# A change to a kernel

A Trainium2 kernel in raw Bass. Each change is traced through the code before it is run; then its result is given, and at the end why.

## The inputs

From the reference program:

~~~python
D_MODEL = 1024
BATCH = 1
SEQ = 1024
DEPTH = 2
CHUNK = 64
Q_BLOCK = 128
RMS_EPS = 1e-6
N_BUCKETS = 32
MAX_DISTANCE = 128
A_HEADS = 4
A_HEAD_DIM = 64
A_V_DIM = 2 * A_HEAD_DIM
A_WIDTH = A_HEADS * A_V_DIM
B_HEADS = 8
B_HEAD_DIM = 64
B_WIDTH = B_HEADS * B_HEAD_DIM
IDX_HEADS = 8
IDX_DIM = 64
TOPK_MAX = 256
BIAS_HEADS = A_HEADS + B_HEADS
L0_WIDTH = A_WIDTH + B_WIDTH
L0_SIZES = (A_HEADS * 2 * A_HEAD_DIM, A_HEADS * 2 * A_HEAD_DIM, A_WIDTH,
            B_WIDTH, B_HEAD_DIM, B_HEAD_DIM,
            IDX_HEADS * IDX_DIM, IDX_DIM, IDX_HEADS,
            L0_WIDTH)
L0_COLS = sum(L0_SIZES)
C_HEADS = 16
C_NOPE = 64
C_ROPE = 32
C_V = 64
Q_LORA = 384
KV_LORA = 256
C_WIDTH = C_HEADS * C_V
ROPE_THETA = 10000.0
L1_SIZES = (Q_LORA, KV_LORA, C_ROPE, C_WIDTH)
L1_COLS = sum(L1_SIZES)
N_EVEN = (DEPTH + 1) // 2
N_ODD = DEPTH // 2
DEPTH_2 = 1
HEAD_DIM = 64
MIX_WIDTH = D_MODEL
ATTN_WIDTH = MIX_WIDTH // 2
FOURIER_WIDTH = MIX_WIDTH - ATTN_WIDTH
Q_PER_KV = 4
def setup_inputs(seed=0):
    out = dict(first_inputs(seed))
    for name, value in second_inputs(seed + 1).items():
        if name != "x":
            out[name + "_2"] = value
    return out
def setup_inputs(seed=0):
    import zlib
    import numpy as np
    out = dict(_drawn_inputs(seed))
    spreads = {}
    factors = {'e_norm': 3.543,
     'e_lam_k1': 5.14,
     'e_lam_q2': 5.408,
     'e_subln': 7.591,
     'o_norm': 8.0,
     'o_q_norm': 8.0,
     'o_kv_norm': 8.0,
     'final_norm': 2.769,
     'rel_bias_2': 4.604,
     'b_ada_2': 3.554,
     'norm_mix_g_2': 8.0,
     'norm_ffn_g_2': 8.0,
     'b_fourier_2': 8.0,
     'q_norm_g_2': 8.0,
     'k_norm_g_2': 8.0,
     'sink_2': 8.0}
    for name, (base, spread) in spreads.items():
        noise = np.random.default_rng([zlib.crc32(name.encode()), seed]).standard_normal(out[name].shape)
        drawn = base * np.exp(spread * noise) if base else spread * noise
        out[name] = __import__('jax').numpy.asarray(drawn.astype(out[name].dtype))
    for name, factor in factors.items():
        out[name] = (out[name] * factor).astype(out[name].dtype)
    return out
~~~

## The kernel

This version passes the check below. Parts that the changes do not touch are left out, as marked.

~~~python
import math
from contextlib import ExitStack
import numpy as np
import concourse.bass as bass
from concourse import mybir
F32 = mybir.dt.float32
F32R = mybir.dt.float32r
I32 = mybir.dt.int32
U32 = mybir.dt.uint32
ALU = mybir.AluOpType
ACT = mybir.ActivationFunctionType
AX = mybir.AxisListType
P = 128
SEQ = 1024
D = 1024
NB = SEQ // P
KD = D // P
# ... lines 18 to 31 left out
class Core:
    def __init__(self, nc, ctx):
        self.nc, self.ctx = nc, ctx
        self.scope = ctx
        self.taken = []
    def sb(self, name, shape, dtype=F32):
        return self.scope.enter_context(self.nc.sbuf_tensor(name, shape, dtype))
    def sem(self, name):
        self.taken.append(self.nc.alloc_semaphore(name=name))
# ... lines 41 to 49 left out
class Chain:
    def __init__(self, core, name):
        self.sem, self.n, self.eng = core.sem(name), 0, None
# ... lines 53 to 58 left out
def rows(ap):
    return ap.rearrange("(k p) n -> p k n", p=P)
def tables_stage(k, a, t):
    nc = k.nc
    with ExitStack() as scope:
# ... lines 64 to 79 left out
        block = scope.enter_context(nc.Block())
# ... lines 81 to 103 left out
        def _(e):
# ... lines 105 to 113 left out
            for i in range(2):
                nc.vector.tensor_tensor_reduce(out=lamp[:, i, :], in0=lamv[:, 2 * i, :], in1=lamv[:, 2 * i + 1, :],
                                               scale=1.0, scalar=0.0, op0=ALU.mult, op1=ALU.add,
# ... lines 117 to 120 left out
def norm_stage(k, tag, t, src, gain, hT, ndim=D, keep=None, mod=None, copy_d=None):
    nc = k.nc
    kc = ndim // P
    with ExitStack() as scope:
        k.scope = scope
        from_dram = keep is None
# ... lines 127 to 136 left out
        per = min(4, kc)
        parts = [(c, min(per, kc - c)) for c in range(0, kc, per)]
        NG = len(parts)
        block = scope.enter_context(nc.Block())
        @block.sync
        def _(sp):
# ... lines 143 to 146 left out
            if copy_d is not None:
# ... lines 148 to 163 left out
        def _(e):
# ... lines 165 to 170 left out
            if mod is not None:
                link(nc.vector.scalar_tensor_tensor(gcol[:], mod[0], 1.0, gcol[:], ALU.add, ALU.mult))
            def move(b):
                for i, (c, n) in enumerate(parts):
# ... lines 175 to 177 left out
                    last = nc.vector.tensor_tensor(
                        dst, t.ps[:, g % 4, 0:n * P].rearrange("p (c n) -> p c n", n=P),
                        gcol[:, c:c + n].unsqueeze(2).broadcast_to([P, n, P]), ALU.mult)
                    if mod is not None:
                        link(last)
                        last = nc.vector.tensor_tensor(dst, dst, mod[1][:, c:c + n].unsqueeze(2).broadcast_to([P, n, P]), ALU.add)
# ... lines 184 to 201 left out
class Strip:
    def __init__(self, kind, n, loads, put):
        self.kind, self.n, self.loads, self.put = kind, n, loads, put
        self.groups = n // P * 2 if kind == "T" else NB
class Projection:
    def __init__(self, k, tag, t, hT, kc, strips, wbuf, banks):
        self.k, self.t, self.hT, self.kc, self.strips, self.w, self.banks = k, t, hT, kc, strips, wbuf, banks
        self.w_in = k.sems(f"{tag}_win", 2)
        self.made = k.sem(f"{tag}_made")
        self.put = k.sem(f"{tag}_put")
        self.first = [sum(s.groups for s in strips[:i]) for i in range(len(strips) + 1)]
        self.loaded = []
        seen = [0, 0]
        for i, s in enumerate(strips):
            seen[i % 2] += 16 * len(s.loads)
            self.loaded.append(seen[i % 2])
    def sp(self, e):
        for i, s in enumerate(self.strips):
            if i >= 2:
                e.wait_ge(self.made, self.first[i - 1])
            for c, ap in s.loads:
                e.dma_start(self.w[i % 2][:, :, c:c + ap.shape[1]], rows(ap)).then_inc(self.w_in[i % 2], 16)
    def pe(self, e):
        nc, hT = self.k.nc, self.hT
        for i, s in enumerate(self.strips):
            e.wait_ge(self.w_in[i % 2], self.loaded[i])
            w = self.w[i % 2]
            for j in range(s.groups):
                g = self.first[i] + j
# ... lines 231 to 243 left out
    def act(self, e):
        for i, s in enumerate(self.strips):
            for j in range(s.groups):
                g = self.first[i] + j
                e.wait_ge(self.made, g + 1)
                s.put(e, j, self.t.ps[:, self.banks[g % len(self.banks)], 0:512 if s.kind == "T" else s.n]).then_inc(self.put, 1)
def put_T(nc, dst, c0=0):
    def put(e, j, ps):
        return nc.scalar.activation(dst[:, c0 + j // 2, (j % 2) * 512:(j % 2 + 1) * 512], ps, ACT.Copy)
    return put
def put_K(nc, dst, c0=0, c1=None):
    def put(e, j, ps):
        return nc.scalar.activation(dst[:, j, c0:c1], ps, ACT.Copy)
    return put
def put_padded(nc, dst):
    def put(e, j, ps):
        s = slice((j % 2) * 512, (j % 2 + 1) * 512)
        nc.scalar.activation(dst[0:64, 0, s], ps[0:64, :], ACT.Copy)
        return nc.scalar.activation(dst[64:128, 1, s], ps[64:128, :], ACT.Copy)
    return put
class GateSpill:
    def __init__(self, k, tag, gate_d):
        self.nc = k.nc
        self.tile = [k.sb(f"{tag}_g{i}", [P, 512]) for i in range(2)]
        self.ready = k.sem(f"{tag}_gready")
        self.stored = k.sems(f"{tag}_gst", 2)
        self.gate_d = gate_d
# ... lines 271 to 276 left out
            e.wait_ge(self.ready, n + 1)
            return self.nc.scalar.nop()
        return put
    def pool(self, e):
        for n in range(2 * NB):
            strip, j = n // NB, n % NB
            e.wait_ge(self.ready, n + 1)
            e.dma_start(self.gate_d[j * P:(j + 1) * P, strip * 512:(strip + 1) * 512],
                        self.tile[n % 2][:]).then_inc(self.stored[n % 2], 16)
        for i in range(2):
            e.wait_ge(self.stored[i], 16 * NB)
class Map:
    def __init__(self, lhsT, rhs, width, adds, sink=None, stage=None):
        self.lhsT, self.rhs, self.width, self.adds, self.sink, self.stage = lhsT, rhs, width, adds, sink, stage
class Unit:
    def __init__(self, block, maps, values, out, last, after=None):
        self.block, self.maps, self.values, self.out, self.last, self.after = block, maps, values, out, last, after
# ... lines 294 to 300 stand in the diff
        for u, unit in enumerate(units):
            self.vfirst.append(n)
            n += len(unit.maps)
            two += len(unit.maps) == 2
            self.joins.append(two)
            self.unit_of += [u] * len(unit.maps)
        self.width = max(u.maps[0].width for u in units)
        sb, sem = k.sb, k.sem
        self.p = [sb(f"{tag}_p{i}", [P, self.width]) for i in range(4)]
        self.pT = [sb(f"{tag}_pT{i}", [P, 4 * P]) for i in range(2)]
        self.mixT = sb(f"{tag}_mixT", [P, turns, P])
        self.stat = sb(f"{tag}_stat", [P, 6, 8])
        self.y = [sb(f"{tag}_y{i}", [P, D]) for i in range(2)]
        self.qk = sem(f"{tag}_scores")
        self.mx = sem(f"{tag}_max")
        self.pr = sem(f"{tag}_probs")
        self.ready = sem(f"{tag}_joined")
        self.tr = sem(f"{tag}_turned")
        self.trm = sem(f"{tag}_turned_moved")
        self.av = sem(f"{tag}_summed")
        self.ov = sem(f"{tag}_out_moved")
        self.mixed = sem(f"{tag}_mixed")
        self.ft = sem(f"{tag}_end_made")
        self.fm = sem(f"{tag}_end_moved")
        self.yr = sem(f"{tag}_y_done")
# ... lines 326 to 332 stand in the diff
            g += len(u.groups)
        self.gfirst.append(g)
        self.nturn = (turns + 3) // 4
        self.nend = self.nturn + 2
    def S(self, v):
        return self.t.ps[:, 2 * (v % 2):2 * (v % 2) + 2, :].rearrange("p b n -> p (b n)")
    def pe_scores(self, e, u, only=None):
        nc = self.k.nc
        for i, m in enumerate(self.units[u].maps):
            if only is not None and i != only:
                continue
            v = self.vfirst[u] + i
            if self.q_ready:
                self.q_ready(e, u, v)
            if v >= 2:
                e.wait_ge(self.pr, v - 1)
            S = self.S(v)
# ... lines 350 to 353 left out
    def pe_turn(self, e, u):
        nc, unit, v = self.k.nc, self.units[u], self.vfirst[u]
# ... lines 356 to 359 left out
        for i, (c, n) in enumerate(unit.groups):
            g = self.gfirst[u] + i
            if g >= 2:
                e.wait_ge(self.trm, g - 1)
            for j in range(n):
                last = nc.tensor.transpose(self.t.ps[:, 4 + g % 2, j * P:(j + 1) * P],
                                           self.p[v % 4][:, (c + j) * P:(c + j + 1) * P], self.t.ident[:])
            last.then_inc(self.tr, 1)
    def pe_sum(self, e, u):
        nc, unit = self.k.nc, self.units[u]
        if u:
            e.wait_ge(self.ov, u)
        O = self.t.ps[:, 6, 0:unit.out.shape[1]]
        for i, (c, n) in enumerate(unit.groups):
            g = self.gfirst[u] + i
            e.wait_ge(self.trm, g + 1)
            for j in range(n):
# ... lines 377 to 423 stand in the diff
                    e.wait_ge(self.tr, g + 1)
                    if g >= 2:
                        e.wait_ge(self.av, g - 1)
                    nc.scalar.activation(self.pT[g % 2][:, 0:n * P], t.ps[:, 4 + g % 2, 0:n * P],
                                         ACT.Copy).then_inc(self.trm, 1)
            if nxt is not None:
                for i, m in enumerate(self.units[nxt].maps):
                    v = self.vfirst[nxt] + i
                    s = slice(v % 8, v % 8 + 1)
                    e.wait_ge(self.mx, v + 1)
                    if v >= 4:
                        e.wait_ge(self.tr, self.gfirst[self.unit_of[v - 4] + 1])
                    if m.sink is not None:
                        nc.scalar.activation(self.stat[:, 4, s], m.sink, ACT.Exp, bias=self.stat[:, 1, s])
# ... lines 438 to 456 stand in the diff
        def scores(u, only):
            for i, m in enumerate(self.units[u].maps):
                if i != only:
                    continue
                v = self.vfirst[u] + i
                s = slice(v % 8, v % 8 + 1)
                e.wait_ge(self.qk, v + 1)
                S, top, far = self.S(v), st[:, 0, s], None
                def add_max(c, tile):
                    part = S[:, c:c + tile.shape[1]]
                    return nc.vector.tensor_tensor_reduce(out=part, in0=part, in1=tile, scale=1.0, scalar=-3.0e38,
                                                          op0=ALU.add, op1=ALU.max, accum_out=top)
                if m.adds[0][1] is None:
                    c = m.adds[0][0]
                    link(nc.vector.memset(S[0:CHUNK, c:c + CHUNK], NEG))
                    link(nc.vector.reduce_max(top, S[:, 0:m.width], AX.X))
                elif len(m.adds) == 2:
# ... lines 474 to 476 left out
                else:
                    if m.adds[0][0]:
                        far = st[:, 4, s]
                        link.note(nc.vector.reduce_max(far, S[:, 0:m.adds[0][0]], AX.X))
                    link(add_max(*m.adds[0]))
                if far is not None:
                    nc.vector.tensor_scalar(st[:, 1, s], top, far, -self.scale, ALU.max, ALU.mult).then_inc(self.mx, 1)
                elif m.sink is not None:
                    link(nc.vector.tensor_scalar(top, top, self.scale, m.sink, ALU.mult, ALU.max))
                    nc.vector.tensor_scalar(st[:, 1, s], top, -1.0, None, ALU.mult).then_inc(self.mx, 1)
                else:
                    nc.vector.tensor_scalar(st[:, 1, s], top, -self.scale, None, ALU.mult).then_inc(self.mx, 1)
        def join(u):
            v, two = self.vfirst[u], len(self.units[u].maps) == 2
            s = slice(v % 8, v % 8 + 1)
            e.wait_ge(self.pr, v + len(self.units[u].maps))
            if two:
# ... lines 494 to 496 left out
                w = self.units[u].maps[0].width
# ... lines 498 to 500 left out
            elif self.units[u].maps[0].sink is not None:
                link(nc.vector.tensor_tensor(st[:, 2, s], st[:, 2, s], st[:, 4, s], ALU.add))
            link(nc.vector.reciprocal(st[:, 5, u % 8:u % 8 + 1], st[:, 2, s]))
        def out(u):
            e.wait_ge(self.av, self.gfirst[u + 1])
            dv = self.units[u].out.shape[1]
            nc.vector.tensor_scalar(self.units[u].out, self.t.ps[:, 6, 0:dv],
                                    st[:, 5, u % 8:u % 8 + 1], None, ALU.mult).then_inc(self.ov, 1)
            if self.units[u].after:
                e.wait_ge(self.ov, u + 1)
                self.units[u].after(e)
            if self.units[u].last and self.mix_end:
                e.wait_ge(self.ov, u + 1)
                self.mix_end(e, self.units[u].block)
        for far, nxt, cur, _ in self.steps():
            two = nxt is not None and len(self.units[nxt].maps) == 2
            if two:
                join(nxt)
            if far is not None:
                scores(far, 0)
            if nxt is not None and not two:
                join(nxt)
            if cur is not None:
                b = self.units[cur].block
                if b >= 2 and self.units[cur - 1].last:
                    e.wait_ge(self.fm, (b - 1) * self.nend)
                out(cur)
            if far is not None and len(self.units[far].maps) == 2:
                scores(far, 1)
    def pool(self, e, b):
        e.wait_ge(self.fm, (b + 1) * self.nend)
        self.add_end(e, b, self.y[b % 2]).then_inc(self.yr, 1)
        e.wait_ge(self.yr, b + 1)
    def store(self, e, b, dst):
        e.wait_ge(self.yr, b + 1)
        e.dma_start(dst[b * P:(b + 1) * P, :], self.y[b % 2][:]).then_inc(self.yst[b % 2], 16)
    def stored(self, e):
        for i in range(2):
            e.wait_ge(self.yst[i], 16 * (NB // 2))
def offset_bias(tensor_ap, heads, first, n):
    return bass.AP(tensor_ap.tensor, heads[0] * P * REL_LEN + REL_ZERO - first,
# ... lines 542 to 549 left out
def layer0(k, a, t):
    nc = k.nc
    with ExitStack() as persist:
# ... lines 553 to 560 left out
        with ExitStack() as proj:
            k.scope = proj
            hT = k.sb("l0_hT", [P, KD, SEQ])
            norm_stage(k, "n0", t, a["x"][0], a["e_norm"][0], hT)
            layer0_project(k, a, t, proj, hT, qaT, kaT, va, qbT, kbz, vw, sel)
        layer0_attend(k, a, t, qaT, kaT, va, qbT, kbz, vw, sel)
def layer0_project(k, a, t, scope, hT, qaT, kaT, va, qbT, kbz, vw, sel):
    nc = k.nc
    k.scope = scope
    w = [k.sb(f"l0_w{i}", [P, KD, 512]) for i in range(2)]
# ... lines 571 to 575 left out
    early = Projection(k, "l0e", t, hT, KD, [
# ... lines 577 to 581 left out
        block = s.enter_context(nc.Block())
# ... lines 583 to 599 left out
    late = Projection(k, "l0l", t, hT, KD, [
# ... lines 601 to 612 left out
        block = s.enter_context(nc.Block())
# ... lines 614 to 664 left out
def layer0_attend(k, a, t, qaT, kaT, va, qbT, kbz, vw, sel):
    nc = k.nc
    with ExitStack() as scope:
        k.scope = scope
        bias = k.sb("l0_bias", [P, 12, 2 * P])
        wo = k.sb("l0_wo", [P, KD, D])
# ... lines 671 to 677 left out
        w_in, b_in, biased = k.sem("l0_wo_in"), k.sem("l0_bias_in"), k.sem("l0_bias_ready")
# ... lines 679 to 684 left out
        units = []
        for b in range(NB):
# ... lines 687 to 689 left out
            for h in range(A_HEADS):
                maps = [Map(qz[h % 2][m][:], kaT[:, h, 0:w], w, [near(h, b)]) for m in range(2)]
                units.append(Unit(b, maps, lambda c, h=h: va[:, c, h * A_V:(h + 1) * A_V],
                                  mix[:, h * A_V:(h + 1) * A_V], False,
                                  lambda e, b=b, h=h: after_a(e, b, h)))
            for h in range(B_HEADS):
                adds = [near(A_HEADS + h, b)]
                if b in SEL_AT:
                    adds.append((0, sel[:, SEL_AT[b]:SEL_AT[b] + w]))
                c0 = A_HEADS * A_V + h * B_DIM
                units.append(Unit(b, [Map(qbT[:, h // 2, q], kbz[:, h % 2, 0:w], w, adds)],
# ... lines 701 to 703 left out
        def q_ready(e, u, v):
# ... lines 705 to 708 left out
        def squares(e, b, h):
            part = t.mix[b % 2][:, h * A_V:(h + 1) * A_V]
            at.link(nc.vector.tensor_tensor_reduce(out=sq[:], in0=part, in1=part, scale=1.0, scalar=0.0,
                                                   op0=ALU.mult, op1=ALU.add, accum_out=ms[:, 0, h:h + 1]))
        def norm_a(e, b):
# ... lines 714 to 722 left out
            if b == 0:
                e.wait_ge(w_in, 32)
                link(V.tensor_scalar(subln[:], subln[:], 1.0 - LAM_INIT, None, ALU.mult))
            for h in range(A_HEADS):
                part = t.mix[b % 2][:, h * A_V:(h + 1) * A_V]
                last = V.scalar_tensor_tensor(part, part, y[:, h:h + 1], subln[:], ALU.mult, ALU.mult)
            last.then_inc(normed, 1)
        def after_a(e, b, h):
            squares(e, b, h)
            if h == A_HEADS - 1:
                norm_a(e, b)
        def gate_mix(e, b):
            e.wait_ge(g_in, 16 * (b + 1))
            e.wait_ge(normed, b + 1)
            e.wait_ge(at.ov, len(units) // NB * (b + 1))
            mix = t.mix[b % 2]
            nc.gpsimd.tensor_tensor(mix[:], mix[:], G[:], ALU.mult).then_inc(at.mixed, 1)
            e.wait_ge(at.mixed, b + 1)
        def add_end(e, b, y):
# ... lines 742 to 748 stand in the diff
            e.dma_start(bias[:, :, :], offset_bias(t.rel1_d, range(12), P, 2 * P)).then_inc(b_in, 16)
            e.dma_start(subln[:], a["e_subln"].broadcast_to([P, A_V])).then_inc(w_in, 16)
            e.dma_start(wo[:], rows(a["e_w_o"][0])).then_inc(w_in, 16)
            for b in range(NB):
                if b:
                    e.wait_ge(at.mixed, b)
                e.dma_start(G[:], t.gate_d[b * P:(b + 1) * P, :]).then_inc(g_in, 16)
                if b >= 2:
                    e.wait_ge(at.yr, b - 1)
                e.dma_start(xb[b % 2][:], a["x"][0][b * P:(b + 1) * P, :]).then_inc(x_in[b % 2], 16)
                if b:
                    at.store(e, b - 1, t.x1_d)
            at.store(e, NB - 1, t.x1_d)
            at.stored(e)
        @block.tensor
        def _(e):
            at.pe(e)
# ... lines 766 to 773 left out
            at.dve(e)
        @block.gpsimd
        def _(e):
            for i in range(2):
                for m in range(2):
                    nc.gpsimd.memset(qz[i][m][64 * (1 - m):64 * (1 - m) + 64, :], 0.0).then_inc(zeroed, 1)
            e.wait_ge(zeroed, 4)
            def stage(b, h):
                for m in range(2):
                    n = 2 * (A_HEADS * b + h) + m
                    if n >= 4:
                        e.wait_ge(at.qk, staged_map(n - 4) + 1)
                    nc.gpsimd.tensor_copy(qz[h % 2][m][64 * m:64 * m + 64, :],
                                          qaT[64 * m:64 * m + 64, h, b * P:(b + 1) * P]).then_inc(staged, 1)
                e.wait_ge(staged, n + 1)
            for b in range(NB):
                for h in range(A_HEADS):
# ... lines 791 to 797 stand in the diff
    nc = k.nc
    with ExitStack() as persist:
        k.scope = persist
        kT = k.sb("l1_kT", [C_DIM, C_HEADS, SEQ])
        v = k.sb("l1_v", [P, NB, C_HEADS * C_V])
        with ExitStack() as latents:
            k.scope = latents
            lat = k.sb("l1_lat", [P, NB, Q_LORA + KV_LORA + C_ROPE])
            with ExitStack() as proj:
                k.scope = proj
                hT = k.sb("l1_hT", [P, KD, SEQ])
                norm_stage(k, "n1", t, t.x1_d, a["o_norm"][0], hT)
                layer1_project(k, a, t, proj, hT, lat)
            k.scope = latents
            qlT = k.sb("l1_qlT", [P, Q_LORA // P, SEQ])
            klT = k.sb("l1_klT", [P, KV_LORA // P, SEQ])
            norm_stage(k, "nq", t, None, a["o_q_norm"][0], qlT, Q_LORA, lat[:, :, 0:Q_LORA])
# ... lines 815 to 817 left out
def layer1_project(k, a, t, scope, hT, lat):
    nc = k.nc
    k.scope = scope
    w = [k.sb(f"l1_w{i}", [P, KD, 512]) for i in range(2)]
# ... lines 822 to 824 left out
    pr = Projection(k, "l1", t, hT, KD, [
# ... lines 826 to 831 left out
        block = s.enter_context(nc.Block())
# ... lines 833 to 844 left out
def layer1_heads(k, a, t, lat, qlT, klT, kT, v):
    nc, ps = k.nc, t.ps
    HALF = C_ROPE // 2
    KQ, KK = Q_LORA // P, KV_LORA // P
    with ExitStack() as scope:
# ... lines 850 to 865 left out
        block = scope.enter_context(nc.Block())
        @block.sync
        def _(e):
# ... lines 869 to 874 left out
            e.dma_start(wq[:], rows(a["o_w_uq"][0])).then_inc(wq_in, 16)
# ... lines 876 to 881 left out
        def _(e):
# ... lines 883 to 904 left out
            def project(b):
                for i in range(NQ):
                    group(lambda c: qlT[:, c, b * P:(b + 1) * P], lambda c: wq[:, c, i * 512:(i + 1) * 512], KQ, 512)
            project(0)
            for b in range(NB):
                if b + 1 < NB:
                    project(b + 1)
# ... lines 912 to 923 left out
        def _(e):
            g = 0
            for i in range(NK):
                h, half = i // 2 * 2, slice(i % 2 * 512, i % 2 * 512 + 512)
                e.wait_ge(made, g + 1)
                nc.scalar.activation(kT[0:C_NOPE, h, half], ps[0:64, g % 4, :], ACT.Copy)
                nc.scalar.activation(kT[0:C_NOPE, h + 1, half], ps[64:128, g % 4, :], ACT.Copy).then_inc(moved, 1)
                g += 1
            for i in range(NV):
                e.wait_ge(made, g + 1)
                nc.scalar.activation(v[:, i // 2, i % 2 * 512:i % 2 * 512 + 512], ps[:, g % 4, :], ACT.Copy).then_inc(moved, 1)
                g += 1
            def project(b):
# ... lines 937 to 939 left out
                for i in range(NQ):
                    e.wait_ge(made, g + 1)
                    nc.scalar.activation(qtok[b % 2][:].rearrange("p h n -> p (h n)")[:, i * 512:(i + 1) * 512],
                                         ps[:, g % 4, :], ACT.Copy).then_inc(moved, 1)
                    g += 1
            project(0)
            for b in range(NB):
                if b + 1 < NB:
                    project(b + 1)
                if b >= 2:
                    e.wait_ge(stored[b % 2], 16 * (b // 2))
                for i in range(4):
                    e.wait_ge(qturn, 4 * b + i + 1)
                    nc.scalar.activation(qT[b % 2][:, 4 * i:4 * i + 4, :].rearrange("p h n -> p (h n)"),
                                         ps[0:C_DIM, 4 + i, :], ACT.Copy).then_inc(qmoved, 1)
# ... lines 955 to 979 left out
class Modulation:
    PARTS = 16
    def __init__(self, k, a, t):
        self.nc, self.t, self.W = k.nc, t, a["w_ada_2"][0]
        self.n = 6 * D // self.PARTS
        self.steps = self.PARTS * KD // 2
        self.w = [k.sb(f"ada_w{i}", [P, 2, self.n]) for i in range(2)]
        self.acc = k.sb("ada_acc", [P, self.n])
        self.c = k.sb("ada_c", [P, KD])
        self.c_dram = a["c_2"][0]
        self.c_in, self.silu, self.w_in = k.sem("ada_c_in"), k.sem("ada_silu"), k.sems("ada_in", 2)
        self.done, self.out, self.ops = k.sem("ada_done"), k.sem("ada_out"), 0
# ... lines 992 to 994 left out
    def load(self, e, i):
        part, c = i // 4, i % 4 * 2
        e.dma_start(self.w[i % 2][:], rows(self.W[c * P:(c + 2) * P, part * self.n:(part + 1) * self.n])).then_inc(self.w_in[i % 2], 16)
# ... lines 998 to 1002 left out
    def step(self, e, i):
        pool, part = self.nc.gpsimd, i // 4
        def op(ins):
            self.ops += 1
            ins.then_inc(self.done, 1)
            e.wait_ge(self.done, self.ops)
        e.wait_ge(self.w_in[i % 2], 16 * (i // 2 + 1))
        for j in range(2):
            c = i % 4 * 2 + j
            dst = self.w[i % 2][:, j, :] if c else self.acc[:]
            if c == 0 and part:
                e.wait_ge(self.out, 16 * part)
            op(pool.tensor_tensor(dst, self.w[i % 2][:, j, :], self.c[:, c:c + 1].broadcast_to([P, self.n]), ALU.mult))
            if c:
                op(pool.tensor_tensor(self.acc[:], self.acc[:], dst, ALU.add))
        if i + 2 < self.steps:
            self.load(e, i + 2)
        if i % 4 == 3:
            e.dma_start(self.t.ada_d[:, part * self.n:(part + 1) * self.n], self.acc[:]).then_inc(self.out, 16)
def layer1_attend(k, a, t, kT, v):
    nc = k.nc
    with ExitStack() as scope:
        k.scope = scope
        wo = k.sb("l1_wo", [P, KD, D])
# ... lines 1027 to 1030 left out
        w_in, g_in = k.sem("l1_wo_in"), k.sem("l1_g_in")
        ada = Modulation(k, a, t)
        x_in, q_in = k.sems("l1_x_in", 2), k.sems("l1_q_in", 2)
        units = []
        for b in range(NB):
            w = (b + 1) * P
            for h in range(C_HEADS):
                units.append(Unit(b, [Map(qT[b % 2][:, h, :], kT[:, h, 0:w], w, [(w - CHUNK, None)])],
                                  lambda c, h=h: v[:, c, h * C_V:(h + 1) * C_V],
                                  t.mix[b % 2][:, h * C_V:(h + 1) * C_V], h == C_HEADS - 1))
        def q_ready(e, u, v):
            if u % C_HEADS == 0:
                b = u // C_HEADS
                e.wait_ge(q_in[b % 2], 16 * (b // 2 + 1))
        def mix_end(e, b):
            e.wait_ge(g_in, 16 * (b + 1))
            nc.vector.tensor_tensor(t.mix[b % 2][:], t.mix[b % 2][:], G[:], ALU.mult).then_inc(at.mixed, 1)
        def add_end(e, b, y):
            if b == 0:
                e.wait_ge(w_in, 16)
# ... lines 1051 to 1072 stand in the diff
            at.stored(e)
        @block.tensor
        def _(e):
            e.wait_ge(w_in, 16)
            at.pe(e)
        @block.scalar
        def _(e):
            ada.act(e)
            at.act(e)
        @block.vector
        def _(e):
            at.dve(e)
# ... lines 1085 to 1096 stand in the diff
    nc, ps = k.nc, t.ps
    NM = 6 * KD
    with ExitStack() as scope:
        k.scope = scope
        part = k.sb("mod_part", [P, NM * P])
        ones = k.sb("mod_ones", [P, 1])
        b_row = k.sb("mod_b", [NM, P])
        m_row = k.sb("mod_rows", [NM, P])
        b_col = k.sb("mod_bcol", [P, NM])
        p_in, b_in, one, made, turned, added, out = (k.sem(f"mod_{n}") for n in ("in", "b_in", "one", "made", "turned", "added", "out"))
        block = scope.enter_context(nc.Block())
        @block.sync
        def _(e):
            e.dma_start(part[:], t.ada_d).then_inc(p_in, 16)
            e.dma_start(b_row[:], a["b_ada_2"][0].rearrange("(j p) -> j p", p=P)).then_inc(b_in, 16)
            e.wait_ge(added, 3)
            e.dma_start(t.mod_d.rearrange("(j p) -> j p", p=P), m_row[:]).then_inc(out, 16)
            e.wait_ge(out, 16)
# ... lines 1115 to 1145 left out
        block = scope.enter_context(nc.Block())
# ... lines 1147 to 1175 left out
def mixing(k, a, t):
    with ExitStack() as persist:
# ... lines 1178 to 1182 left out
        with ExitStack() as scope:
# ... lines 1184 to 1187 left out
            with ExitStack() as inner:
                k.scope = inner
                hT = k.sb("m_hT", [P, KD, SEQ])
                with ExitStack() as xs:
# ... lines 1192 to 1194 left out
                    norm_stage(k, "nm", t, None, a["norm_mix_g_2"][0], hT, D, X, (t.mod[:, KD:2 * KD], t.mod[:, 0:KD]))
                k.scope = inner
                w = [k.sb(f"m_w{i}", [P, KD, 512]) for i in range(2)]
                W = a["w_in_2"][0]
                def put_kv(e, j, ps):
                    k.nc.scalar.activation(ktok[:, j, :], ps[:, 0:P], ACT.Copy)
                    return k.nc.scalar.activation(v[:, j, :], ps[:, P:2 * P], ACT.Copy)
                pr = Projection(k, "m", t, hT, KD, [
# ... lines 1203 to 1218 left out
def fourier_stage(k, a, t, ufT, yfT, qtok, ktok, qT, kz):
    nc, ps = k.nc, t.ps
    PAIRS = 4
    with ExitStack() as scope:
# ... lines 1223 to 1238 left out
        block = scope.enter_context(nc.Block())
        @block.sync
        def _(e):
# ... lines 1242 to 1247 left out
            for i, n in enumerate(("c_seq_cos", "c_seq_sin")):
                e.dma_start(seq[i][:], rows(a[n])).then_inc(seq_in[i], 16)
# ... lines 1250 to 1292 left out
        def _(e):
            for g in range(2 * NB):
                e.wait_ge(amade, g + 1)
                b, h = g // 2, g % 2
                nc.scalar.activation(ab[:, b, 2 * h:2 * h + 2, :, :].rearrange("p a b c -> p (a b c)"),
                                     ps[:, g % 4, :], ACT.Copy).then_inc(amoved, 1)
# ... lines 1299 to 1304 left out
            for b in range(NB):
                e.wait_ge(turned, b + 1)
                s = slice(b * P, (b + 1) * P)
                nc.scalar.activation(qT[:, :, s], ps[:, 4, :].rearrange("p (c n) -> p c n", n=P), ACT.Copy, scale=gq[:])
                for i in range(W_KV):
                    for par in range(2):
                        r = slice(64 * par, 64 * par + 64)
                        last = nc.scalar.activation(kz[r, i, par, s], ps[64 * i:64 * i + 64, 5, 0:P], ACT.Copy, scale=gk[r, :])
# ... lines 1313 to 1335 left out
def window_attend(k, a, t, yfT, qT, kz, v):
    nc = k.nc
    with ExitStack() as scope:
        k.scope = scope
        bias = k.sb("w_bias", [P, W_HEADS, 3 * P])
        wo = k.sb("w_wo", [P, KD, D])
# ... lines 1342 to 1345 left out
        w_in, b_in = k.sem("w_wo_in"), k.sem("w_bias_in")
        x_in = k.sems("w_x_in", 2)
        scaled = k.sem("w_scaled")
        units = []
        for b in range(NB):
            k0, k1 = max(b - 1, 0), min(b + 2, NB)
            off = (k0 - b + 1) * P
            w = (k1 - k0) * P
            for h in range(W_HEADS):
                kv = h // (W_HEADS // W_KV)
                units.append(Unit(b, [Map(qT[:, h // 2, b * P:(b + 1) * P], kz[:, kv, h % 2, k0 * P:k1 * P], w,
                                          [(0, bias[:, h, off:off + w])], sink=sink[:, h:h + 1])],
                                  lambda c, k0=k0, kv=kv: v[:, k0 + c, kv * W_DIM:(kv + 1) * W_DIM],
                                  t.mix[b % 2][:, h * W_DIM:(h + 1) * W_DIM], h == W_HEADS - 1))
        def mix_end(e, b):
            nc.vector.nop().then_inc(at.mixed, 1)
        def add_end(e, b, y):
            nc.gpsimd.tensor_tensor(y[:], y[:], g1[:], ALU.mult).then_inc(scaled, 1)
            e.wait_ge(scaled, b + 1)
            e.wait_ge(x_in[b % 2], 16 * (b // 2 + 1))
# ... lines 1366 to 1372 stand in the diff
            e.dma_start(bias[:, :, :], offset_bias(t.rel2_d, range(8), P, 3 * P)).then_inc(b_in, 16)
            e.dma_start(sink[:], a["sink_2"].broadcast_to([P, W_HEADS])).then_inc(b_in, 16)
            e.dma_start(wo[:], rows(a["w_out_2"][0])).then_inc(w_in, 16)
            e.dma_start(g1[:], t.mod_d[2 * D:3 * D].unsqueeze(0).broadcast_to([P, D])).then_inc(w_in, 16)
            for b in range(NB):
                if b >= 2:
                    e.wait_ge(at.yr, b - 1)
                e.dma_start(xb[b % 2][:], t.x3_d[b * P:(b + 1) * P, :]).then_inc(x_in[b % 2], 16)
                if b:
                    at.store(e, b - 1, t.out)
            at.store(e, NB - 1, t.out)
            at.stored(e)
        @block.tensor
        def _(e):
            e.wait_ge(w_in, 32)
            at.pe(e)
        @block.scalar
# ... lines 1390 to 1397 left out
        def _(e):
            e.wait_ge(w_in, 32)
            for b in range(NB):
                at.pool(e, b)
def experts(k, a, t):
    nc = k.nc
    with ExitStack() as persist:
# ... lines 1405 to 1407 left out
        with ExitStack() as scope:
            k.scope = scope
            hT = k.sb("e_hT", [P, KD, SEQ])
            norm_stage(k, "ne", t, t.out, a["norm_ffn_g_2"][0], hT, D, None,
                       (t.mod[:, 4 * KD:5 * KD], t.mod[:, 3 * KD:4 * KD]), t.xn_d)
            router_stage(k, a, t, hT, gate_w, token)
        expert_stage(k, a, t, gate_w, token)
def router_stage(k, a, t, hT, gate_w, token):
    nc, ps = k.nc, t.ps
    E = EXPERTS
    with ExitStack() as scope:
        k.scope = scope
        wr = k.sb("r_w", [P, KD, E])
# ... lines 1421 to 1426 left out
        w_in, made, sub, ex, soft, turned, moved, chosen, back = (
            k.sem(f"r_{n}") for n in ("w_in", "made", "sub", "exp", "soft", "turned", "moved", "chosen", "back"))
        link = Chain(k, "r_chain")
        block = scope.enter_context(nc.Block())
        per = lambda i: s[:, i, :].unsqueeze(2).broadcast_to([P, NB, E])
        @block.sync
        def _(e):
            e.dma_start(wr[:], rows(a["w_router_2"][0])).then_inc(w_in, 16)
        @block.tensor
        def _(e):
            e.wait_ge(w_in, 16)
            for b in range(NB):
                for c in range(KD):
                    last = nc.tensor.matmul(ps[:, 0, b * E:(b + 1) * E], hT[:, c, b * P:(b + 1) * P], wr[:, c, :],
                                            start=c == 0, stop=c == KD - 1)
# ... lines 1442 to 1454 left out
        def _(e):
# ... lines 1456 to 1461 left out
            nc.vector.tensor_tensor(a_, logits, per(0), ALU.subtract).then_inc(sub, 1)
# ... lines 1463 to 1465 left out
            nc.vector.tensor_tensor(a_, a_, per(2), ALU.mult).then_inc(soft, 1)
# ... lines 1467 to 1477 left out
def expert_stage(k, a, t, gate_w, token):
    nc, ps = k.nc, t.ps
    HK = KD // 2
    SLOTS = 3
    with ExitStack() as scope:
# ... lines 1483 to 1486 left out
        xf = k.sb("x_f", [P, KD, P])
        xT = [k.sb(f"x_T{part}", [P, KD, P], F32R) for part in "hl"]
        h = k.sb("x_h", [P, FF])
        hT = [k.sb(f"x_hT{part}", [P, KD, P], F32R) for part in "hl"]
        yo = k.sb("x_y", [P, D])
        g2 = k.sb("x_g2", [P, D])
        gain = k.sb("x_gain", [P, KD])
        w_in = k.sems("x_w_in", SLOTS)
# ... lines 1495 to 1502 left out
        block = scope.enter_context(nc.Block())
# ... lines 1504 to 1507 left out
        def _(e):
            e.dma_start(g2[:], t.mod_d[5 * D:6 * D].unsqueeze(0).broadcast_to([P, D])).then_inc(small, 16)
            e.dma_start(gain[:], a["norm_ffn_g_2"][0].rearrange("(c p) -> p c", p=P), allow_slow_non_contiguous=True).then_inc(small, 16)
            def load(x, i):
# ... lines 1512 to 1514 left out
                e.dma_start(raw[i % SLOTS][:], rows(src)).then_inc(w_in[i % SLOTS], 16)
# ... lines 1516 to 1539 left out
        def _(e):
            def turn_x(x):
# ... lines 1542 to 1544 left out
                for c in range(KD):
# ... lines 1546 to 1563 left out
            for x in range(EXPERTS):
# ... lines 1565 to 1572 left out
                for c in range(KD):
# ... lines 1574 to 1580 left out
        def _(e):
            def high(n):
                if n >= N:
                    return
                e.wait_ge(w_in[n % SLOTS], 16 * (n // SLOTS + 1))
                if n >= SLOTS:
                    e.wait_ge(w_used, n - SLOTS + 1)
                nc.scalar.activation(flat(w[n % SLOTS][0][:]), flat(raw[n % SLOTS][:]), ACT.Copy).then_inc(w_high, 1)
            def x_high(x):
# ... lines 1590 to 1592 left out
                nc.scalar.activation(flat(xT[0][:]), flat(xf[:]), ACT.Copy).then_inc(xhigh, 1)
# ... lines 1594 to 1596 left out
            for x in range(EXPERTS):
# ... lines 1598 to 1604 left out
                for i in range(2):
                    e.wait_ge(hturn, 2 * x + i + 1)
                    nc.scalar.activation(flat(hT[0][:, 4 * i:4 * i + 4, :]), ps[:, 2 + i, :], ACT.Copy).then_inc(hhigh, 1)
# ... lines 1608 to 1613 left out
        def _(e):
# ... lines 1615 to 1621 left out
            def move_x(x):
                if x:
                    e.wait_ge(xready, x)
                for i in range(2):
# ... lines 1626 to 1629 left out
                    nc.vector.tensor_tensor(dst, dst, col(t.mod[:, 3 * KD:4 * KD]), ALU.add).then_inc(xmoved, 1)
# ... lines 1631 to 1634 left out
            link(nc.vector.scalar_tensor_tensor(gain[:], t.mod[:, 4 * KD:5 * KD], 1.0, gain[:], ALU.add, ALU.mult))
# ... lines 1636 to 1665 left out
def shared(k):
    t = Shared()
    t.ps = k.ctx.enter_context(k.nc.psum_tensor("ps", [P, 8, 512], F32))
# ... lines 1669 to 1679 left out
    t.mod = k.sb("mod", [P, 6 * KD])
    t.qT_d = k.dram("qT_d", [NB, C_DIM, C_HEADS * P])
    return t
def constants():
# ... lines 1684 to 1686 left out
    far = 8 + (np.log(np.maximum(n, 1).astype(np.float32) / np.float32(8)) / np.float32(math.log(16))
               * np.float32(8)).astype(np.int32)
    bucket = np.where(rel > 0, 16, 0) + np.where(n < 8, n, np.minimum(far, 15))
# ... lines 1690 to 1694 left out
    turn = 2 * np.pi * (np.arange(64)[:, None] * np.arange(64)[None, :] % 64) / 64
    norm = 1 / math.sqrt(64 * SEQ)
    chan = np.stack([np.cos(turn), np.sin(turn)], axis=1) * norm
    c["c_chan"] = np.concatenate([chan, chan], axis=2).astype(np.float32)
    turn = 2 * np.pi * (np.arange(SEQ)[:, None] * np.arange(SEQ)[None, :] % SEQ) / SEQ
    c["c_seq_cos"], c["c_seq_sin"] = np.cos(turn).astype(np.float32), -np.sin(turn).astype(np.float32)
# ... lines 1701 to 1715 left out
_INS = ["x", "rel_bias", "e_norm", "e_w_in", "e_lam_q1", "e_lam_k1", "e_lam_q2", "e_lam_k2", "e_subln", "e_w_o",
        "o_norm", "o_w_in", "o_q_norm", "o_w_uq", "o_kv_norm", "o_w_ukv", "o_w_o", "final_norm", "c_2",
# ... lines 1718 to 1731 left out
~~~

## The check

Each version is built for the chip and then run in the instruction-level simulator with its race detector on. The run must end, and the outputs must be finite and agree with the reference within bounds. A version can fail by a data race, a semaphore race, a deadlock, NaN or inf, wrong values, a read of memory that it has not written, or a refusal by the build. The simulator fills memory that was never written with NaN and refuses most reads of bytes that still belong to an earlier tile. The race detector takes semaphore waits and drains, with what follows from them, as order. Queue order serves between TensorE's matmuls and transposes, except in the row-tile case below; on another engine it does not order a compute instruction's write after an earlier compute instruction's read, whatever the distance. It also counts as data races, when nothing orders them, two engines on one PSUM bank and 32-partition quadrant, reads included; two matmuls from different row tiles of one tiling mode into one bank and quadrant; and two Pool instructions in which different Q7 cores both read or both write the same 16 partitions, the cores being counted from each operand's start partition. A wait on an engine's compute instruction covers its earlier compute instructions. Most reads of SBUF or PSUM bytes last written under another tensor's name are refused, padding included.

## Change 1, to the kernel above

~~~diff
--- before.py
+++ after.py
@@ -294,7 +294,7 @@
         self.nk = maps[0].width // P
         self.groups = [(c, min(4, self.nk - c)) for c in range(0, self.nk, 4)]
 class Attention:
-    def __init__(self, k, tag, t, units, scale, turns, lhs_out, w_out, mix_end, root_end, add_end, q_ready=None):
+    def __init__(self, k, tag, t, units, scale, turns, lhs_out, w_out, mix_end, add_end, q_ready=None):
         self.k, self.t, self.units, self.scale = k, t, units, scale
         self.vfirst, self.joins, n, two = [], [], 0, 0
         self.unit_of = []
@@ -326,7 +326,7 @@
         self.yst = k.sems(f"{tag}_ystored", 2)
         self.link = Chain(k, f"{tag}_dve_chain")
         self.turns, self.lhs_out, self.w_out = turns, lhs_out, w_out
-        self.mix_end, self.root_end, self.add_end, self.q_ready = mix_end, root_end, add_end, q_ready
+        self.mix_end, self.add_end, self.q_ready = mix_end, add_end, q_ready
         self.gfirst, g = [], 0
         for u in units:
             self.gfirst.append(g)
@@ -377,47 +377,78 @@
                 last = nc.tensor.matmul(O, self.pT[g % 2][:, j * P:(j + 1) * P], unit.values(c + j),
                                         start=c + j == 0, stop=c + j == unit.nk - 1)
             last.then_inc(self.av, 1)
-    def pe_end(self, e, b):
+    def plan_end(self):
+        per = len(self.units) // NB
+        plan = [[] for _ in range(per)]
+        for i in range(self.nturn):
+            plan[1 + i].append(("turn", i))
+        first = 1 + self.nturn
+        m = (per - 2 - first) // 2
+        for h in range(2):
+            for i in range(m):
+                plan[first + h * m + i].append(("project", h, range(KD * i // m, KD * (i + 1) // m)))
+        return plan
+    def pe_piece(self, e, b, piece):
         nc, t = self.k.nc, self.t
         n0 = b * self.nend
-        e.wait_ge(self.mixed, b + 1)
-        for i in range(self.nturn):
+        if piece[0] == "turn":
+            i = piece[1]
+            if i == 0:
+                e.wait_ge(self.mixed, b + 1)
             if n0 + i:
                 e.wait_ge(self.fm, n0 + i)
             for j in range(4 * i, min(4 * i + 4, self.turns)):
                 last = nc.tensor.transpose(t.ps[:, 7, (j % 4) * P:(j % 4 + 1) * P],
                                            t.mix[b % 2][:, j * P:(j + 1) * P], t.ident[:])
             last.then_inc(self.ft, 1)
-        for h in range(2):
-            e.wait_ge(self.fm, n0 + self.nturn + h)
-            for c in range(KD):
+        else:
+            h, chunks = piece[1:]
+            if 0 in chunks:
+                e.wait_ge(self.fm, n0 + self.nturn + h)
+            for c in chunks:
                 last = nc.tensor.matmul(t.ps[:, 7, :], self.lhs_out(b, c), self.w_out[:, c, h * 512:(h + 1) * 512],
                                         start=c == 0, stop=c == KD - 1)
-            last.then_inc(self.ft, 1)
+            if KD - 1 in chunks:
+                last.then_inc(self.ft, 1)
+    def act_piece(self, e, b, piece):
+        nc, t = self.k.nc, self.t
+        n0 = b * self.nend
+        if piece[0] == "turn":
+            i = piece[1]
+            n = min(4, self.turns - 4 * i)
+            e.wait_ge(self.ft, n0 + i + 1)
+            nc.scalar.activation(self.mixT[:, 4 * i:4 * i + n, :].rearrange("p c n -> p (c n)"),
+                                 t.ps[:, 7, 0:n * P], ACT.Copy).then_inc(self.fm, 1)
+        elif KD - 1 in piece[2]:
+            h = piece[1]
+            e.wait_ge(self.ft, n0 + self.nturn + h + 1)
+            if b >= 2 and h == 0:
+                e.wait_ge(self.yst[b % 2], 16 * (b // 2))
+            nc.scalar.activation(self.y[b % 2][:, h * 512:(h + 1) * 512], t.ps[:, 7, :],
+                                 ACT.Copy).then_inc(self.fm, 1)
     def steps(self):
-        U = len(self.units)
+        U, plan = len(self.units), self.plan_end()
         some = lambda u: u if 0 <= u < U else None
         for s in range(-2, U):
-            end = self.units[s].block - 1 if s > 0 and self.units[s - 1].last else None
-            yield some(s + 2), some(s + 1), some(s), end
-        yield None, None, None, self.units[-1].block
+            b, at = s // len(plan), s % len(plan)
+            yield some(s + 2), some(s + 1), some(s), [(b - 1, p) for p in plan[at]] if b > 0 else []
+        for pieces in plan:
+            yield None, None, None, [(NB - 1, p) for p in pieces]
     def pe(self, e):
-        for far, _, cur, end in self.steps():
+        for far, _, cur, pieces in self.steps():
             if cur is not None:
                 self.pe_turn(e, cur)
             if far is not None:
                 self.pe_scores(e, far, 0)
+            for b, piece in pieces:
+                self.pe_piece(e, b, piece)
             if cur is not None:
                 self.pe_sum(e, cur)
             if far is not None and len(self.units[far].maps) == 2:
                 self.pe_scores(e, far, 1)
-            if end is not None:
-                self.pe_end(e, end)
     def act(self, e):
         nc, t = self.k.nc, self.t
-        for _, nxt, cur, end in self.steps():
-            if end is not None and self.root_end:
-                self.root_end(e, end)
+        for _, nxt, cur, pieces in self.steps():
             if cur is not None:
                 for i, (c, n) in enumerate(self.units[cur].groups):
                     g = self.gfirst[cur] + i
@@ -438,19 +469,8 @@
                     nc.scalar.activation(self.p[v % 4][:, 0:m.width], self.S(v)[:, 0:m.width], ACT.Exp,
                                          bias=self.stat[:, 1, s], scale=self.scale,
                                          accum_out=self.stat[:, 2, s]).then_inc(self.pr, 1)
-            if end is not None:
-                n0 = end * self.nend
-                for i in range(self.nturn):
-                    n = min(4, self.turns - 4 * i)
-                    e.wait_ge(self.ft, n0 + i + 1)
-                    nc.scalar.activation(self.mixT[:, 4 * i:4 * i + n, :].rearrange("p c n -> p (c n)"),
-                                         t.ps[:, 7, 0:n * P], ACT.Copy).then_inc(self.fm, 1)
-                for h in range(2):
-                    e.wait_ge(self.ft, n0 + self.nturn + h + 1)
-                    if end >= 2 and h == 0:
-                        e.wait_ge(self.yst[end % 2], 16 * (end // 2))
-                    nc.scalar.activation(self.y[end % 2][:, h * 512:(h + 1) * 512], t.ps[:, 7, :],
-                                         ACT.Copy).then_inc(self.fm, 1)
+            for b, piece in pieces:
+                self.act_piece(e, b, piece)
     def dve(self, e):
         nc, link, st = self.k.nc, self.link, self.stat
         link.eng = e
@@ -742,7 +762,7 @@
             e.wait_ge(x_in[b % 2], 16 * (b // 2 + 1))
             return nc.gpsimd.tensor_tensor(y[:], y[:], xb[b % 2][:], ALU.add)
         at = Attention(k, "a0", t, units, A_DIM ** -0.5, KD, lambda b, c: at.mixT[:, c, :], wo,
-                       None, None, add_end, q_ready)
+                       None, add_end, q_ready)
         block = scope.enter_context(nc.Block())
         @block.sync
         def _(e):
@@ -791,7 +811,8 @@
                     stage(b, h)
                     if b and h == 2:
                         gate_mix(e, b - 1)
-                        at.pool(e, b - 1)
+                if b:
+                    at.pool(e, b - 1)
             gate_mix(e, NB - 1)
             at.pool(e, NB - 1)
 def layer1(k, a, t):
@@ -1051,22 +1072,25 @@
             e.wait_ge(x_in[b % 2], 16 * (b // 2 + 1))
             return nc.gpsimd.tensor_tensor(y[:], y[:], xb[b % 2][:], ALU.add)
         at = Attention(k, "a1", t, units, C_DIM ** -0.5, KD, lambda b, c: at.mixT[:, c, :], wo,
-                       mix_end, None, add_end, q_ready)
+                       mix_end, add_end, q_ready)
         block = scope.enter_context(nc.Block())
         @block.sync
         def _(e):
-            for b in range(NB):
+            def load_q(b):
                 if b >= 2:
                     e.wait_ge(at.qk, C_HEADS * (b - 1))
                 e.dma_start(qT[b % 2][:].rearrange("p h n -> p (h n)"), t.qT_d[b]).then_inc(q_in[b % 2], 16)
-                if b == 0:
-                    e.dma_start(wo[:], rows(a["o_w_o"][0])).then_inc(w_in, 16)
+            load_q(0)
+            e.dma_start(wo[:], rows(a["o_w_o"][0])).then_inc(w_in, 16)
+            for b in range(NB):
                 if b:
                     e.wait_ge(at.mixed, b)
                 e.dma_start(G[:], t.gate_d[b * P:(b + 1) * P, :]).then_inc(g_in, 16)
                 if b >= 2:
                     e.wait_ge(at.yr, b - 1)
                 e.dma_start(xb[b % 2][:], t.x1_d[b * P:(b + 1) * P, :]).then_inc(x_in[b % 2], 16)
+                if b + 1 < NB:
+                    load_q(b + 1)
                 if b:
                     at.store(e, b - 1, t.x2_d)
             at.store(e, NB - 1, t.x2_d)
@@ -1085,12 +1109,12 @@
         @block.gpsimd
         def _(e):
             ada.start(e)
-            per = ada.steps // NB
-            for b in range(NB):
-                for i in range(per):
-                    ada.step(e, per * b + i)
-                    if b and i == per // 2:
-                        at.pool(e, b - 1)
+            first = [ada.steps * sum(b + 5 for b in range(n)) // sum(b + 5 for b in range(NB)) for n in range(NB + 1)]
+            for b in range(NB):
+                for i in range(first[b], first[b + 1]):
+                    ada.step(e, i)
+                if b:
+                    at.pool(e, b - 1)
             e.wait_ge(ada.out, 16 * ada.PARTS)
             at.pool(e, NB - 1)
 def modulation_stage(k, a, t):
@@ -1366,7 +1390,7 @@
             return nc.gpsimd.tensor_tensor(y[:], y[:], xb[b % 2][:], ALU.add)
         at = Attention(k, "a2", t, units, W_DIM ** -0.5, 4,
                        lambda b, c: yfT[:, c, b * P:(b + 1) * P] if c < 4 else at.mixT[:, c - 4, :], wo,
-                       mix_end, None, add_end)
+                       mix_end, add_end)
         block = scope.enter_context(nc.Block())
         @block.sync
         def _(e):
~~~

### Trace

1. Hunks in order.
 - `Attention.__init__` loses `root_end`, and so does the attribute line.
 - `pe_end` becomes `plan_end`, `pe_piece` and `act_piece`. These touch PSUM bank 7, `mixT`, `y`, and semaphores `mixed`, `fm`, `ft`, `yst`.
 - `steps` yields a list of pieces; `pe` and `act` run them inside the unit steps.
 - Layer 0's call drops a `None`, and its `at.pool(e, b - 1)` moves after the `h` loop.
 - Layer 1's call changes, `load_q` runs one block ahead (`qT`, `q_in`), and the Pool loop splits the `ada` steps by `first`.
 - The window call drops a `None`.

2. Do the arguments still line up? Layer 0 passes `None, add_end, q_ready`, layer 1 `mix_end, add_end, q_ready`, the window `mix_end, add_end`. These match `mix_end, add_end, q_ready=None`. The removed `root_end` was `None` at all three sites, so no wait went with it.

3. `plan_end` by hand, with KD = 8.
 - Layer 0: per 12, nturn 2, first 3, m = 7//2 = 3. Turns sit at 1 and 2. Half 0 sits at 3, 4, 5 with chunks 0-1, 2-4, 5-7; half 1 at 6, 7, 8.
 - Layer 1: per 16, first 3, m = 5. Cuts are 0, 1, 3, 4, 6, 8; half 0 at 3 to 7, half 1 at 8 to 12.
 - Window: `turns` 4, nturn 1, first 2, m = 2. Cuts are 0, 4, 8; places 2 to 5 of 8.
 No range is empty, all chunks appear once, and every index is inside the plan. Each block yields nturn + 2 increments of `ft` and of `fm`, which is `nend`.

4. `steps`: at s = -2 and -1, b is -1, so the list is empty; block 0 is empty too. At s = 12 (layer 0) b = 1 and the pieces name block 0. At s = 95 the pieces name block 6. The tail loop then yields block 7's. Each block is ended once, in order. DVE ignores the fourth field, and the tail triples are `None`, which its tests skip.

5. Bank 7: is anything else writing it while an accumulation stays open across steps? Scores use banks 0-3 (`2 * (v % 2)`), turns 4 and 5, sums 6. The Trainium skill's PSUM page says a first matmul clears bits only in its own 2 KiB bank, so matmuls in other banks between chunks leave the open sum alone. Half 0 starts after `fm >= n0 + nturn`, half 1 after one more, and the next block's first transpose after `fm >= n0`. ScalarE reads only after `ft`, raised by the transpose or by chunk 7. Writes and reads of the bank therefore alternate under waits.

6. `mixT`: can ScalarE overwrite it for block b + 1 under the projections of block b? Its write waits for `ft >= n0 + i + 1`, raised by a transpose behind those matmuls on TensorE; the tensor engine page says matmuls complete in program order. That transpose itself waited on `fm` of the last half. Ordered.

7. `t.mix`: DVE's `out` at the first unit of block b waits `fm >= (b - 1) * nend`. For layer 1, b = 2, that is 4: block 0 entirely ended. Its pieces run in block 1, the last at s = 28, while the wait is met at s = 32. The slot is free and the wait can be satisfied.

8. `y`: for block 2, `if b >= 2 and h == 0` waits `yst[0] >= 16`, the store of block 0. Half 1 follows on ScalarE after that same wait. Pool waits `fm >= (b + 1) * nend`, so both halves have landed before it adds. Covered.

9. Within a step, can TensorE and ScalarE block each other? TensorE runs turn(cur), scores(far), pieces, sum(cur), then the second map's scores. ScalarE runs moves(cur), exps(nxt), pieces. Scores of far need at most `pr` of nxt, done by ScalarE before its pieces. The moves need `tr` of this step and `av` of earlier units: a unit has at most two groups, so group g - 2 belongs to an earlier unit. ScalarE's pieces need only `ft`, raised before `pe_sum`. TensorE's pieces need `fm` from earlier steps. No cycle here.

10. Layer 0 Pool, middle trip b = 3. TensorE's turn 0 of block 2 comes at s = 37 after `pe_scores` of unit 39, which is head 3 of block 3.
 - `stage(3, 2)` needs the scores of unit 36 (s = 34).
 - `gate_mix(2)` needs `ov >= 36`, from s = 35, which needs units up to 37 staged; they are.
 - It also needs `g_in >= 48`: sync's iteration 2 loads G after `mixed >= 2` and after iteration 1's store of block 0 (`yr >= 1`).
 - `stage(3, 3)` follows, needing scores of unit 37 (s = 35).
 - Then `at.pool(2)` waits `fm >= 12`, reached at s = 44.
 Units scored up to that step reach 46, all B heads after 39, so no unstaged query is needed. Unit 48 is first scored at s = 46, after Pool can go on to `stage(4, 0)`. Had the pool call stayed at `h == 2` it would have blocked head 3; the move takes it out of that cycle. The tail does `gate_mix(7)`, whose G load needs `mixed >= 7` and `yr >= 6`, then `pool(7)`.

11. Layer 1 sync. `load_q(0)`, `wo`, then iteration 0: G, xb, `load_q(1)` without a wait into the unused `qT[1]`. Iteration 1: `mixed >= 1`, G, xb, `load_q(2)` after `qk >= 16`, all of block 0's scores, so `qT[0]` is free; then the store of block 0 waits `yr >= 1`. `load_q(b + 1)` needs earlier `yr >= b - 1`, that is pool(b - 2), whose `fm` is reached at step 16(b - 1) + 12; block b + 1's queries are first read at 16b + 14. Iteration 7 skips the load. `mix_end(b)` at 16b + 15 needs G of iteration b, behind that same `yr >= b - 1`. Satisfiable. `q_in[b % 2]` has one transfer in flight: the `qk` wait implies the earlier one was awaited.

12. Layer 1 Pool. `steps` = 64 and the weight sum is 68, so first[0] = 0 and first[8] = 64: all steps run once, in order. `ada.step` waits only on its own loads, stores and `done`, never on attention, so delaying `at.pool` past them cannot hold TensorE in a circle. The pool calls for 0 to 6 come at b = 1 to 7, and 7 after the `out` wait. Its operands are whole 128-partition tiles, so each Q7 core keeps its own rows.

13. Window: Pool calls `at.pool(b)` in order, and xb's reload waits `yr >= b - 1`. `y` for block b waits on a store that sync issues in iteration b - 1, with nothing later in front of it. `mixed` comes from a DVE nop behind `ov >= u + 1`, and the transpose is one step further on. No new hold.

14. Arithmetic: each projection still sums chunks 0 to 7 with start at 0 and stop at 7, from the same operands. No buffer or semaphore was added. Nothing found. The riskiest new access is the projection left open in bank 7 between unit steps; `e.wait_ge(self.fm, n0 + self.nturn + h)` with `if KD - 1 in chunks` closes it. The riskiest wait is layer 0's `at.pool`, closed by its place after `stage(b, 3)`. Left-out lines (`q_ready`, `staged_map`) are unchanged. The forecast is a pass.

Verdict before the run: it passes the check (chance of passing: 90 in 100).

### Result

The version passed the check.

## Why change 1 passed

A near version deadlocked:

~~~text
DeadlockException: Deadlock detected!
simulate(): machine quiescent with 11 timeline(s) still parked — deadlock:
  Core 0: PE waits for PL, PL waits for ACT, ACT waits for PE.
  The program has branches, so an instruction said to be still to come may never run.
  Core 0: PE is stuck at I-2710 (EventSemaphore, just before kernel.py:352): l0_staged (Sem147) is 16 and must be >= 17. PL I-6971 (TensorCopy, kernel.py:806) would add 1, but comes 3 instructions after I-6967, where PL is stuck; 47 more instructions would add to it.
[cut]
~~~

From that version to this one:

~~~diff
--- before.py
+++ after.py
@@ -384,5 +384,5 @@
             plan[1 + i].append(("turn", i))
         first = 1 + self.nturn
-        m = min((per - first) // 2, 6)
+        m = (per - 2 - first) // 2
         for h in range(2):
             for i in range(m):
~~~

The riskiest place is layer 0's Pool. After `stage(1, 3)` it runs `at.pool(e, 0)`, which waits `fm >= 4`, and only then `stage(2, 0)`, which raises `staged` to 17. TensorE runs `pe_scores` before the step's pieces, and unit 24 (block 2, head 0) is scored at s = 22, place 10. Block 0's last projection piece must therefore stand at place 9 or earlier.

`m = (per - 2 - first) // 2` gives 3 for per 12, first 3: halves at 3-5 and 6-8, the last at s = 20. ScalarE can raise `fm` to 4, Pool goes on, and unit 24 is staged.

The near version's `min((per - first) // 2, 6)` gives 4: halves at 3-6 and 7-10, the last at s = 22, behind unit 24's scores. That is the message: TensorE holds at `l0_staged` 16, needing 17; blocks 0 and 1 make exactly 16 copies. Pool waits for ScalarE (likely `fm` in `at.pool`, I-6967), and ScalarE waits for TensorE (likely `ft` of that last piece). The 47 later copies fit a total of 64.

The rule comes from the code: a wait in queue order must not precede the instruction that its own increment depends on. The same cycle would be expected to hang a chip; not run.

The trace in hindsight. Step 10 decided it: `fm` 12 at s = 44, before unit 48 is scored at s = 46.

Step 14 is false in "closed by its place after `stage(b, 3)`": the near version has that place and deadlocks; the `- 2` in `m` is also needed.

Step 4 is false in "At s = 12 (layer 0) b = 1 and the pieces name block 0" and "At s = 95 the pieces name block 6": places 0 and 11 are empty; before the tail, pieces run from s = 13 to s = 92.

Step 9 is false in "ScalarE's pieces need only `ft`": from block 2 on, the last piece of half 0 also waits for `yst`, as step 8 says.

Step 13 is false in "the transpose is one step further on": the last unit is at 8b + 7, the transpose at 8b + 9, two steps.

Step 10's `stage` waits pass through `staged_map`, which is left out. The pass settles the waits of steps 9 to 13 for the simulator.

To carry over. When work is spread over later steps of an in-order queue, compute the step of its last piece and check that it precedes the first wait on that queue whose increment another engine gives only after that piece.
